# A change to a kernel

A Trainium2 kernel in Tile for eight cores. Each change is traced through the code before it is run; then its result is given, and at the end why.

## The inputs

From the reference program:

~~~python
D_MODEL = 1024
BATCH = 1
SEQ = 256
DEPTH = 1
DEC_BATCH = 1
DEC_SEQ = 1024
PAST_LEN = 128
N_META = 16
GRID_W = 64
HEAD_DIM = 64
ATTN_WIDTH = D_MODEL // 2
N_Q_HEADS = ATTN_WIDTH // HEAD_DIM
N_KV_HEADS = N_Q_HEADS // 4
Q_PER_KV = N_Q_HEADS // N_KV_HEADS
KV_WIDTH = N_KV_HEADS * HEAD_DIM
FOURIER_WIDTH = D_MODEL // 2
N_FOURIER_GROUPS = 4
FOURIER_GROUP = FOURIER_WIDTH // N_FOURIER_GROUPS
D_FF = -(-(8 * D_MODEL) // (3 * 256)) * 256
IN_WIDTH = ATTN_WIDTH + 2 * KV_WIDTH + FOURIER_WIDTH + 2 * D_MODEL
ROPE_AXIS_DIM = HEAD_DIM // 2
ROPE_THETA = 10000.0
Q_BLOCK = 128
EPS = 1e-6
kernel_name = "hybrid_fnet_gqa_axial_rope_encoder"
_drawn_inputs = setup_float32
def setup_float32(seed: int = 0) -> dict:
    key = jax.random.key(0)
    ks = jax.random.split(key, 14)
    def w(k, shape, fan_in, extra=1.0):
        return jax.random.normal(k, shape, jnp.float32) * (fan_in ** -0.5) * extra
    def gain(k, shape):
        return 1.0 + 0.02 * jax.random.normal(k, shape, jnp.float32)
    return {
        "x_prompt": jax.random.normal(ks[0], (BATCH, SEQ, D_MODEL), jnp.float32),
        "x_sample": jax.random.normal(ks[1], (DEC_BATCH, DEC_SEQ, D_MODEL), jnp.float32),
        "meta_tokens": jax.random.normal(ks[2], (N_META, D_MODEL), jnp.float32),
        "norm_mix_g": gain(ks[3], (DEPTH, D_MODEL)),
        "w_in": w(ks[4], (DEPTH, D_MODEL, IN_WIDTH), D_MODEL),
        "q_norm_g": gain(ks[5], (DEPTH, HEAD_DIM)),
        "k_norm_g": gain(ks[6], (DEPTH, HEAD_DIM)),
        "w_attn_o": w(ks[7], (DEPTH, ATTN_WIDTH, D_MODEL), ATTN_WIDTH),
        "w_four_o": w(ks[8], (DEPTH, FOURIER_WIDTH, D_MODEL), FOURIER_WIDTH),
        "w_out": w(ks[9], (DEPTH, D_MODEL, D_MODEL), D_MODEL),
        "norm_ffn_g": gain(ks[10], (DEPTH, D_MODEL)),
        "w_ffn_in": w(ks[11], (DEPTH, D_MODEL, 2 * D_FF), D_MODEL),
        "w_ffn_out": w(ks[12], (DEPTH, D_FF, D_MODEL), D_FF),
        "final_norm_g": gain(ks[13], (D_MODEL,)),
    }
def setup_float32(seed=0):
    import zlib
    import numpy as np
    out = dict(_drawn_inputs(seed))
    spreads = {}
    factors = {'norm_mix_g': 6.827,
     'q_norm_g': 8.0,
     'k_norm_g': 8.0,
     'norm_ffn_g': 4.168,
     'final_norm_g': 2.739}
    for name, (base, spread) in spreads.items():
        noise = np.random.default_rng([zlib.crc32(name.encode()), seed]).standard_normal(out[name].shape)
        drawn = base * np.exp(spread * noise) if base else spread * noise
        out[name] = __import__('jax').numpy.asarray(drawn.astype(out[name].dtype))
    for name, factor in factors.items():
        out[name] = (out[name] * factor).astype(out[name].dtype)
    return out
def setup_inputs():
    return {k: jnp.asarray(v).astype(jnp.bfloat16) for k, v in setup_float32(0).items()}
~~~

## The kernel

This version passes the check below. Parts that the changes do not touch are left out, as marked.

~~~python
import numpy as np
import ml_dtypes
from concourse import mybir
import concourse.bass as bass
from concourse.libnrt import PhysicalAddress, get_dma_mask_from_physical, logical_to_physical_core_id
A8 = ("core_a", "core_b", "hbm")
BF = mybir.dt.bfloat16
F16 = mybir.dt.float16
F32 = mybir.dt.float32
ACT = mybir.ActivationFunctionType
ALU = mybir.AluOpType
AX = mybir.AxisListType
NT = 160
NX = 176
GROUPS = [list(range(8))]
def input_shard_spec():
    return {"x_sample": (None, A8, None), "x_prompt": (None, A8, None), "w_ffn_out": (None, "hbm", None)}
def _consts():
    bf = ml_dtypes.bfloat16
    ident = np.eye(128)
    ones = np.ones((128, 128))
    blk = np.kron(np.eye(2), np.ones((64, 64)))
    cb = np.concatenate([ident, ones, blk], 1).astype(bf)
    d = np.arange(128)
    perm = np.zeros((128, 128))
# ... lines 26 to 31 left out
    rope = np.zeros((8, 128, 2, NX))
# ... lines 33 to 58 left out
def peer(arm, rank):
    lg = arm.logical - arm.logical % 8 + rank
    phys = logical_to_physical_core_id(lg, arm.node_id_4 & 1, trn_type="TRN2")
    pa = PhysicalAddress.from_phys(phys)
    return dict(pid=pa.pnc, routing_id=pa.rid, dma_engine_mask=get_dma_mask_from_physical(arm.pa.phys, phys))
def chunks(n, c):
    return [(i, min(c, n - i)) for i in range(0, n, c)]
def kernel(tc, ins, outs):
# ... lines 67 to 75 left out
    ET = mybir.EngineType
    PE, V, A, G, SP = nc.tensor, nc.vector, nc.scalar, nc.gpsimd, nc.sync
    NA = 96
    NB = 64
    from contextlib import ExitStack
    with ExitStack() as es:
        cp = es.enter_context(tc.tile_pool(name="cp", bufs=1))
        wk = es.enter_context(tc.tile_pool(name="wk", bufs=2))
        pp = es.enter_context(tc.tile_pool(name="pp", bufs=1, space=bass.MemoryType.PSUM))
        wp = es.enter_context(tc.tile_pool(name="wp", bufs=1))
        es.enter_context(tc.manual_schedule(engines={ET.PE, ET.DVE, ET.Activation, ET.Pool, ET.SP}))
        def pA(shape, dt=F32, name="pa", tag="A"):
            return pp.tile(shape, dt, name=name, tag=tag, bufs=2)
        xs = cp.tile([128, 1024], BF, name="xs", tag="xs")
        xp = cp.tile([48, 1024], BF, name="xp", tag="xp")
        cb = cp.tile([128, 3, 128], BF, name="cb")
        cf = cp.tile([128, 5, 128], F16, name="cf")
        gal = cp.tile([32, 128], BF, name="gal")
        V.memset(gal[:], 0.0)
        wz = wk.tile([128, 256], BF, name="wz", bufs=1)
        V.memset(wz[:], 0.0)
        def warm(n):
            pw = pA([128, 256], F32, "pw", "A")
            for _ in range(n):
                PE.matmul(pw[:], lhsT=wz[:, 0:128], rhs=wz[:], start=True, stop=True)
        warm(14)
        SP.dma_start(out=xs[:], in_=ins["x_sample"][0])
        A.dma_start(out=xp[0:32], in_=ins["x_prompt"][0])
        A.dma_start(out=xp[32:48], in_=ins["meta_tokens"][:, :])
        SP.dma_start(out=cb[:], in_=cb_d[:, :].rearrange("p (a b) -> p a b", a=3))
        SP.dma_start(out=cf[:], in_=cf_d[:, :].rearrange("p (a b) -> p a b", a=5))
        for i, nm in enumerate(("norm_mix_g", "norm_ffn_g", "final_norm_g")):
            a = ins[nm][0] if nm != "final_norm_g" else ins[nm]
            G.dma_start(out=gal[8 * i:8 * i + 8], in_=a.rearrange("(k p) -> k p", p=128))
        A.preload_act_table_set("natural_log_exp_and_others")
        ident = cb[:, 0, :]
        ones = cb[:, 1, :]
        blk = cb[:, 2, :]
        perm = cf[:, 0, :]
        identh = cf[:, 3, :]
        swap = cf[:, 4, :]
        w_in = ins["w_in"][0].rearrange("(k p) f -> p k f", p=128)
        w_kv = wp.tile([128, 8, 256], BF, name="w_kv")
        SP.dma_start(out=w_kv[:], in_=w_in[:, :, 512:768])
        for i, nm in enumerate(("q_norm_g", "k_norm_g")):
            SP.dma_start(out=gal[24 + i:25 + i].rearrange("o (h d) -> o h d", h=2), in_=ins[nm][:, :].unsqueeze(1).to_broadcast([1, 2, 64]))
        w_q = wp.tile([128, 8, 512], BF, name="w_q", tag="ring", bufs=7)
        SP.dma_start(out=w_q[:], in_=w_in[:, :, 0:512])
        rope = cp.tile([128, 2, NX], F16, name="rope")
        SP.dma_start(out=rope[:], in_=rope_d[bass.ds(pid, 1)].squeeze(0))
        w_f = wp.tile([128, 8, 512], BF, name="w_f", tag="late2")
        SP.dma_start(out=w_f[:], in_=w_in[:, :, 768:1280])
        eps = cp.tile([128, 1], F32, name="eps")
        V.memset(eps[:], 1e-6)
        mh = cp.tile([128, 2], F32, name="mh")
        V.memset(mh[:], -0.5)
        onef = cp.tile([128, 128], F32, name="onef")
        G.memset(onef[:], 1.0)
        idf = cp.tile([128, 128], F32, name="idf")
        kk = cp.tile([128, 2, NX], F16, name="kk")
        vs = cp.tile([128, 128], BF, name="vs")
        vp = cp.tile([32, 128], BF, name="vp")
        fs = cp.tile([128, 512], BF, name="fs")
        fp = cp.tile([32, 512], BF, name="fp")
        vfm = cp.tile([16, 640], BF, name="vfm")
        kA = cp.tile([128, 8, 2, NT], F16, name="kA", tag="kA")
        vA = cp.tile([128, 8, 128], BF, name="vA")
        vP = cp.tile([32, 8, 128], BF, name="vP")
        fA = cp.tile([128, 8, 512], BF, name="fA", tag="fA")
        fP = cp.tile([32, 8, 512], BF, name="fP", tag="fP")
        vQ = cp.tile([128, 2, 128], BF, name="vQ")
        fQ = cp.tile([128, 2, 512], BF, name="fQ")
        sqd = wk.tile([128, 1024], BF, name="sqd", tag="P")
        sqe = wk.tile([48, 1024], BF, name="sqe", tag="P")
        ssx = cp.tile([128, 2], F32, name="ssx")
        rx = cp.tile([128, 2], F32, name="rx")
        xn = cp.tile([128, 1024], F16, name="xn", tag="xn")
        xpn = cp.tile([48, 1024], F16, name="xpn", tag="xpn")
        V.memset(ssx[:], 1.0)
        A.activation(sqd[:], xs[:], ACT.Square, accum_out=ssx[:, 0:1])
        V.scalar_tensor_tensor(out=sqe[:], in0=xp[:], scalar=1.0, in1=xp[:], op0=ALU.mult, op1=ALU.mult, accum_out=ssx[0:48, 1:2])
        V.tensor_scalar(out=rx[:], in0=ssx[:], scalar1=1.0 / 1024, scalar2=1e-6, op0=ALU.mult, op1=ALU.add)
        G.tensor_tensor(out=rx[:], in0=rx[:], in1=mh[:], op=ALU.pow)
        xT = cp.tile([128, 8, NX], BF, name="xT", tag="xT")
        for hf in range(2):
            ptx = pA([128, 4, 256], BF, "ptx", "S")
            for k in range(4):
                kx = 4 * hf + k
                PE.transpose(ptx[:, k, 0:128], xs[:, kx * 128:(kx + 1) * 128], ident)
                PE.transpose(ptx[:, k, 128:176], xp[:, kx * 128:(kx + 1) * 128], ident[0:48, 0:48])
            A.copy(out=xT[:, 4 * hf:4 * hf + 4], in_=ptx[:, :, 0:NX])
        warm(4)
        g = cp.tile([128, 32], F32, name="g")
        gb = cp.tile([128, 2], F16, name="gb")
        ptg = pA([128, 32], BF, "ptg", "S")
        PE.transpose(ptg[:], gal[:], ident[0:32, 0:32])
        V.tensor_scalar(out=xn[:, 0:512], in0=xs[:, 0:512], scalar1=rx[:, 0:1], scalar2=None, op0=ALU.mult)
        V.tensor_scalar(out=xpn[:, 0:512], in0=xp[:, 0:512], scalar1=rx[0:48, 1:2], scalar2=None, op0=ALU.mult)
        V.tensor_copy(out=g[:], in_=ptg[:])
        V.tensor_scalar(out=xn[:, 512:1024], in0=xs[:, 512:1024], scalar1=rx[:, 0:1], scalar2=None, op0=ALU.mult)
        V.tensor_scalar(out=xpn[:, 512:1024], in0=xp[:, 512:1024], scalar1=rx[0:48, 1:2], scalar2=None, op0=ALU.mult)
        hT = cp.tile([128, 8, NX], F16, name="hT")
        for q in range(4):
            pth = pA([128, 2, 256], F16, "pth", "AT"[q % 2])
            for k in range(2):
                kx = 2 * q + k
                PE.transpose(pth[:, k, 0:128], xn[:, kx * 128:(kx + 1) * 128], identh)
                PE.transpose(pth[:, k, 128:176], xpn[:, kx * 128:(kx + 1) * 128], identh[0:48, 0:48])
            A.activation(hT[:, 2 * q, :], pth[:, 0, 0:NX], ACT.Copy, scale=g[:, 2 * q:2 * q + 1])
            V.tensor_scalar(out=hT[:, 2 * q + 1, :], in0=pth[:, 1, 0:NX], scalar1=g[:, 2 * q + 1:2 * q + 2], scalar2=None, op0=ALU.mult)
        gpm = cp.tile([128, 2], F32, name="gpm")
        V.tensor_copy(out=gb[:], in_=ptg[:, 24:26])
        pgp = pA([128, 2], F32, "pgp", "S")
        qT = cp.tile([128, 4, NT], F16, name="qT")
        ropeg = cp.tile([128, 2, 2, NX], F16, name="ropeg")
        class Rope:
            def __init__(s, src, nb, width, gi, out, tg):
                s.src, s.nb, s.w, s.gi, s.out, s.tg = src, nb, width, gi, out, tg
                t = lambda dt, n: wk.tile([128, nb, width], dt, name=n + "%d" % nb, bufs=1)
                s.sq, s.rs = t(BF, "sqk"), t(F32, "rsk")
                s.qn, s.t1, s.t2 = t(F16, "qn"), t(F32, "t1"), t(F32, "t2")
            def tab(s, i):
                return ropeg[:, s.gi, i, 0:s.w].unsqueeze(1).to_broadcast([128, s.nb, s.w])
            def a_sq(s):
                A.activation(s.sq[:], s.src, ACT.Square)
            def p_sum(s):
                s.ps = pA([128, s.nb, s.w], F32, "psn", s.tg)
                PE.matmul(s.ps[:], lhsT=blk, rhs=s.sq[:], start=True, stop=True)
            def a_rs(s):
                A.activation(s.rs[:], s.ps[:], ACT.Ln, bias=eps[:], scale=1.0 / 64)
                A.activation(s.rs[:], s.rs[:], ACT.Exp, scale=-0.5)
            def v_qn(s):
                V.tensor_tensor(out=s.qn[:], in0=s.src, in1=s.rs[:], op=ALU.mult)
                G.tensor_tensor(out=s.t1[:], in0=s.qn[:], in1=s.tab(0), op=ALU.mult)
            def p_perm(s):
                s.pr = pA([128, s.nb, s.w], F32, "psr", s.tg)
                PE.matmul(s.pr[:], lhsT=perm, rhs=s.qn[:], start=True, stop=True)
            def v_out(s):
                V.tensor_tensor(out=s.t2[:], in0=s.pr[:], in1=s.tab(1), op=ALU.mult)
                V.tensor_tensor(out=s.out, in0=s.t1[:], in1=s.t2[:], op=ALU.add)
        cc_cm = tc.collective(replica_groups=GROUPS, shared_outs=[kA[:], vA[:], vP[:], fA[:], fP[:]], sems=5)
        cc = cc_cm.__enter__()
        w_g = [wp.tile([128, 8, 512], BF, name="w_g%d" % i, tag="ring", bufs=7) for i in range(4)]
        tg = cp.tile([128, 16, NT], BF, name="tg")
        def gates(m0, mn):
            pg = pA([128, 3, NT], F32, "pg", "A")
            for m in range(mn):
                mm = m0 + m
                for k in range(8):
                    PE.matmul(pg[:, m, :], lhsT=w_g[mm // 4][:, k, (mm % 4) * 128:(mm % 4) * 128 + 128], rhs=hT[:, k, 0:NT], start=(k == 0), stop=(k == 7))
            return lambda: A.activation(tg[:, m0:m0 + mn, :], pg[:, 0:mn, :], ACT.Tanh, scale=0.5)
        oT = cp.tile([128, 4, NT], BF, name="oT")
        mm_ = cp.tile([128, 2, 4], F32, name="mm_")
        smS = cp.tile([128, 2, 4, 16], F32, name="smS")
        S, P, PM, PT, st, TT = {}, {}, {}, {}, {}, {}
        def pe_s(p):
            for h in (2 * p, 2 * p + 1):
                S[h] = pA([128, 1024], F32, "S", "S")
            for c in range(2):
                for lo in range(2):
                    PE.matmul(S[2 * p + lo][:, c * 512:c * 512 + 512], lhsT=qT[64 * lo:64 * lo + 64, p, 0:128], rhs=kA[64 * lo:64 * lo + 64, c * 4:c * 4 + 4, (p // 2) ^ lo, 0:128], start=True, stop=True)
        def v_max(h):
            st[h] = wk.tile([128, 8], F32, name="st", bufs=4)
            V.reduce_max(st[h][:, 0:1], S[h][:], axis=AX.X)
            V.tensor_scalar(out=st[h][:, 1:2], in0=st[h][:, 0:1], scalar1=mm_[:, h % 2, h // 2:h // 2 + 1], scalar2=-0.125, op0=ALU.max, op1=ALU.mult)
        def a_exp(h):
            kv, b = h // 4, h % 4
            if b == 0:
                PT[kv] = wk.tile([128, 8, 4, 128], BF, name="PT", bufs=1)
                PM[kv] = wk.tile([128, 4, 16], BF, name="PM")
            P[h] = wk.tile([128, 1024], BF, name="P")
            A.activation(P[h][:], S[h][:], ACT.Exp, bias=st[h][:, 1:2], scale=0.125, accum_out=st[h][:, 2:3])
            A.activation(PM[kv][:, b, :], smS[:, h % 2, h // 2, :], ACT.Exp, bias=st[h][:, 1:2], scale=0.125, accum_out=st[h][:, 3:4])
        def v_norm(h):
            kv, b = h // 4, h % 4
            V.tensor_tensor(out=st[h][:, 4:5], in0=st[h][:, 2:3], in1=st[h][:, 3:4], op=ALU.add)
            V.reciprocal(out=st[h][:, 5:6], in_=st[h][:, 4:5])
            V.tensor_scalar(out=P[h][:], in0=P[h][:], scalar1=st[h][:, 5:6], scalar2=None, op0=ALU.mult)
            G.tensor_scalar(out=PM[kv][:, b, :], in0=PM[kv][:, b, :], scalar1=st[h][:, 5:6], scalar2=None, op0=ALU.mult)
        def pe_t(h):
            TT[h] = pA([128, 8, 128], BF, "TT", "T")
            for c in range(8):
                PE.transpose(TT[h][:, c, :], P[h][:, c * 128:c * 128 + 128], ident)
        def ev_t(h, act):
            kv, b = h // 4, h % 4
            if act:
                A.copy(out=PT[kv][:, 4:8, b, :], in_=TT[h][:, 4:8, :])
            else:
                V.tensor_copy(out=PT[kv][:, 0:4, b, :], in_=TT[h][:, 0:4, :])
        PTm = {}
        def pv_m(kv):
            pm = pA([16, 4, 128], BF, "pm", "T")
            for b in range(4):
                PE.transpose(pm[:, b, :], PM[kv][:, b, :], ident)
            PTm[kv] = wk.tile([16, 4, 128], BF, name="PTm")
            A.copy(out=PTm[kv][:], in_=pm[:])
        def pv_out(kv):
            lo = 64 * kv
            po = pA([128, 2, 128], F32, "po", "A" if kv == 0 else "S")
            for c in range(8):
                for l in range(2):
                    PE.matmul(po[64 * l:64 * l + 64], lhsT=vA[:, c, lo:lo + 64], rhs=PT[kv][:, c].rearrange("p (b l) q -> p l b q", l=2)[:, l], start=(c == 0), stop=False)
            for l in range(2):
                PE.matmul(po[64 * l:64 * l + 64], lhsT=vfm[:, lo:lo + 64], rhs=PTm[kv][:].rearrange("p (b l) q -> p l b q", l=2)[:, l], start=False, stop=True)
            A.copy(out=oT[:, 2 * kv:2 * kv + 2, 0:128], in_=po[:])
        pk = pA([128, 1, NX], F32, "pk", "A")
        for k in range(8):
            PE.matmul(pk[:, 0, :], lhsT=w_kv[:, k, 0:128], rhs=hT[:, k, :], start=(k == 0), stop=(k == 7))
        PE.matmul(pgp[:], lhsT=perm, rhs=gb[:], start=True, stop=True)
        V.tensor_copy(out=gpm[:], in_=pgp[:])
        for i in (1, 0):
            G.tensor_scalar(out=ropeg[:, i, 0, :], in0=rope[:, 0, :], scalar1=g[:, 24 + i:25 + i], scalar2=None, op0=ALU.mult)
            G.tensor_scalar(out=ropeg[:, i, 1, :], in0=rope[:, 1, :], scalar1=gpm[:, i:i + 1], scalar2=None, op0=ALU.mult)
        G.tensor_copy(out=idf[:], in_=ident)
        def q_block(p, b2, b):
            for k in range(8):
                PE.matmul(p[:, b2, :], lhsT=w_q[:, k, 128 * b:128 * b + 128], rhs=hT[:, k, 0:NT], start=(k == 0), stop=(k == 7))
        rk = Rope(pk[:], 1, NX, 1, kk[:, 0:1, :], "T")
        rk.a_sq()
        pv = pA([128, 2, 512], F32, "pv", "S")
        for i, (t0, tn) in enumerate(((0, 128), (128, 48))):
            for k in range(8):
                PE.matmul(pv[0:tn, i, 0:128], lhsT=hT[:, k, t0:t0 + tn], rhs=w_kv[:, k, 128:256], start=(k == 0), stop=(k == 7))
            if i == 0:
                rk.p_sum()
        rk.a_rs()
        rk.v_qn()
        A.copy(out=vs[:], in_=pv[:, 0, 0:128])
        A.copy(out=vp[:], in_=pv[0:32, 1, 0:128])
        A.copy(out=vfm[:, 0:128], in_=pv[32:48, 1, 0:128])
        pq0 = pA([128, 2, NT], F32, "pq", "A")
        q_block(pq0, 0, 0)
        rk.p_perm()
        q_block(pq0, 1, 1)
        rk.v_out()
        psw = pA([128, NX], F32, "psw", "T")
        PE.matmul(psw[:], lhsT=swap, rhs=kk[:, 0, :], start=True, stop=True)
        V.tensor_copy(out=kk[:, 1, :], in_=psw[:])
        RP = "R p f -> S p R f"
        i0 = cc.remote_dma_broadcast_einops(kA[:], kk[:, :, 0:NT], remote_sem=cc.sems[0], repeat="R p a f -> S p R a f")
        i1 = cc.remote_dma_broadcast_einops(vA[:], vs[:], remote_sem=cc.sems[1], repeat=RP)
        i2 = cc.remote_dma_broadcast_einops(vP[:], vp[:], remote_sem=cc.sems[2], repeat=RP)
        for s_, n_, d_ in zip(cc.sems, (i0, i1, i2), (kA, vA, vP)):
            cc.wait_inc(s_, n_, acquire=[d_[:]])
        css = cp.tile([128, 8, 256], F16, name="css", tag="css")
        G.memset(w_g[0][0:1, 0, 0:2], 0.0)
        for i in range(4):
            SP.dma_start(out=w_g[i][:], in_=w_in[:, :, 1280 + 512 * i:1792 + 512 * i])
        SP.dma_start(out=css[:], in_=css_d[bass.ds(pid, 1)].squeeze(0))
        csm = cp.tile([16, 320], F16, name="csm")
        SP.dma_start(out=csm[:], in_=csm_d[bass.ds(pid, 1)].squeeze(0))
        csp = cp.tile([128, 2, 64], F16, name="csp")
        SP.dma_start(out=csp[:], in_=csp_d[bass.ds(pid, 1)].squeeze(0))
        def pe_sm(kv):
            for lo in range(2):
                sm = pA([128, 2, 16], F32, "sm", "T")
                for j in range(2):
                    PE.matmul(sm[:, j, :], lhsT=qT[64 * lo:64 * lo + 64, 2 * kv + j, 0:128], rhs=kk[64 * lo:64 * lo + 64, kv ^ lo, 160:176], start=True, stop=True)
                V.reduce_max(mm_[:, lo, 2 * kv:2 * kv + 2], sm[:], axis=AX.X)
                V.tensor_copy(out=smS[:, lo, 2 * kv:2 * kv + 2], in_=sm[:])
        r0 = Rope(pq0[:], 2, NT, 0, qT[:, 0:2, :], "T")
        r0.a_sq()
        pq1 = pA([128, 2, NT], F32, "pq", "A")
        q_block(pq1, 0, 2)
        r0.p_sum()
        r0.a_rs()
        q_block(pq1, 1, 3)
        r0.v_qn()
        pf0 = pA([128, 512], F32, "pf", "S")
        for k in range(8):
            PE.matmul(pf0[:], lhsT=hT[:, k, 0:128], rhs=w_f[:, k, :], start=(k == 0), stop=(k == 7))
            if k == 1:
                r0.p_perm()
        r0.v_out()
        r1 = Rope(pq1[:], 2, NT, 0, qT[:, 2:4, :], "T")
        r1.a_sq()
        A.copy(out=fs[:], in_=pf0[:])
        r1.p_sum()
        pf1 = pA([128, 256], F32, "pf", "A")
        for k in range(8):
            for l in range(2):
                PE.matmul(pf1[64 * l:64 * l + 48], lhsT=hT[:, k, 128:176], rhs=w_f[:, k, 256 * l:256 * l + 256], start=(k == 0), stop=(k == 7))
        pe_sm(0)
        pe_s(0)
        r1.a_rs()
        v_max(0)
        a_exp(0)
        for l in range(2):
            A.copy(out=fp[:, 256 * l:256 * l + 256], in_=pf1[64 * l:64 * l + 32])
            A.copy(out=vfm[:, 128 + 256 * l:384 + 256 * l], in_=pf1[64 * l + 32:64 * l + 48])
        r1.v_qn()
        r1.p_perm()
        v_max(1)
        r1.v_out()
        i3 = cc.remote_dma_broadcast_einops(fA[:], fs[:], remote_sem=cc.sems[3], repeat=RP)
        i4 = cc.remote_dma_broadcast_einops(fP[:], fp[:], remote_sem=cc.sems[4], repeat=RP)
        w_aof = wp.tile([128, 2, 4, 1024], BF, name="w_aof", tag="late1")
# ... lines 373 to 375 left out
        for s_, n_, d_ in zip(cc.sems[3:], (i3, i4), (fA, fP)):
            cc.wait_inc(s_, n_, acquire=[d_[:]])
        cc_cm.__exit__(None, None, None)
        qP = cp.tile([128, 4, 32], F16, name="qP")
        for kv in range(2):
            for lo in range(2):
                A.dma_start(out=qP[64 * kv:64 * kv + 64].rearrange("p (bb l) q -> p bb l q", l=2)[:, :, lo, :], in_=qT[64 * lo:64 * lo + 64, 2 * kv:2 * kv + 2, 128:160])
        for a in range(4):
            SP.dma_start(out=vQ[32 * a:32 * a + 32, :, :], in_=vP[:].rearrange("p (b a) f -> p b a f", a=4)[:, :, a, :])
        SP.dma_start(out=w_aof[:, 0], in_=ins["w_attn_o"][0].rearrange("(k p) f -> p k f", p=128))
        SP.dma_start(out=w_aof[:, 1], in_=ins["w_four_o"][0].rearrange("(k p) f -> p k f", p=128))
        for a in range(4):
            SP.dma_start(out=fQ[32 * a:32 * a + 32, :, :], in_=fP[:].rearrange("p (b a) f -> p b a f", a=4)[:, :, a, :])
        w_o = wp.tile([128, 8, 1024], BF, name="w_o", tag="late2")
        SP.dma_start(out=w_o[:], in_=ins["w_out"][0].rearrange("(k p) f -> p k f", p=128))
        yT = cp.tile([128, 4, NT], BF, name="yT")
        def fourier_a(j):
            fc = slice(128 * j, 128 * j + 128)
            pf = pA([128, 320], F32, "pfo", "A")
            for c in range(8):
                PE.matmul(pf[:, 0:256], lhsT=fA[:, c, fc], rhs=css[:, c, :], start=(c == 0), stop=False)
            PE.matmul(pf[:, 0:256], lhsT=vfm[:, 128 + 128 * j:256 + 128 * j], rhs=csm[:, 0:256], start=False, stop=True)
            for c in range(2):
                PE.matmul(pf[:, 256:320], lhsT=fQ[:, c, fc], rhs=csp[:, c, :], start=(c == 0), stop=False)
            PE.matmul(pf[:, 256:320], lhsT=vfm[:, 128 + 128 * j:256 + 128 * j], rhs=csm[:, 256:320], start=False, stop=True)
            ab = wk.tile([128, 320], BF, name="ab")
            V.tensor_copy(out=ab[:], in_=pf[:])
            return ab
        def fourier_b(j, ab):
            py = pA([128, NT], F32, "py", "T")
            PE.matmul(py[:, 0:128], lhsT=cf[:, 1, :], rhs=ab[:, 0:128], start=True, stop=False)
            PE.matmul(py[:, 0:128], lhsT=cf[:, 2, :], rhs=ab[:, 128:256], start=False, stop=True)
            PE.matmul(py[:, 128:160], lhsT=cf[:, 1, :], rhs=ab[:, 256:288], start=True, stop=False)
            PE.matmul(py[:, 128:160], lhsT=cf[:, 2, :], rhs=ab[:, 288:320], start=False, stop=True)
            V.tensor_copy(out=yT[:, j, :], in_=py[:])
        class Prompt:
            def __init__(s, kv):
                s.kv, s.lo = kv, 64 * kv
            def s1(s):
                lo = s.lo
                s.S = pA([128, 272], F32, "Sp", "S")
                lq = qP[lo:lo + 64].rearrange("p b q -> p (b q)")
                PE.matmul(s.S[:, 0:256], lhsT=lq, rhs=kA[lo:lo + 64, :, 0, 128:160], start=True, stop=True)
                PE.matmul(s.S[:, 256:272], lhsT=lq, rhs=kk[lo:lo + 64, 0, 160:176], start=True, stop=True)
                s.st = wk.tile([128, 8], F32, name="st", bufs=4)
                V.reduce_max(s.st[:, 0:1], s.S[:], axis=AX.X)
                V.tensor_scalar(out=s.st[:, 1:2], in0=s.st[:, 0:1], scalar1=-0.125, scalar2=None, op0=ALU.mult)
                s.P = wk.tile([128, 272], BF, name="Pp")
                A.activation(s.P[:], s.S[:], ACT.Exp, bias=s.st[:, 1:2], scale=0.125, accum_out=s.st[:, 2:3])
            def s2(s):
                V.reciprocal(out=s.st[:, 3:4], in_=s.st[:, 2:3])
                V.tensor_scalar(out=s.P[:], in0=s.P[:], scalar1=s.st[:, 3:4], scalar2=None, op0=ALU.mult)
                T = pA([128, 3, 128], BF, "Tp", "T")
                PE.transpose(T[:, 0, :], s.P[:, 0:128], ident)
                PE.transpose(T[:, 1, :], s.P[:, 128:256], ident)
                PE.transpose(T[0:16, 2, :], s.P[:, 256:272], ident)
                s.PT = wk.tile([128, 3, 128], BF, name="PTp")
                A.copy(out=s.PT[:, 0:2], in_=T[:, 0:2])
                A.copy(out=s.PT[0:16, 2], in_=T[0:16, 2])
            def s3(s):
                lo = s.lo
                po = pA([128, 2, 32], F32, "pop", "S")
                for c in range(3):
                    for l in range(2):
                        if c < 2:
                            PE.matmul(po[64 * l:64 * l + 64], lhsT=vQ[:, c, lo:lo + 64], rhs=s.PT[:, c, :].rearrange("p (b l q) -> p l b q", l=2, b=2)[:, l], start=(c == 0), stop=False)
                        else:
                            PE.matmul(po[64 * l:64 * l + 64], lhsT=vfm[:, lo:lo + 64], rhs=s.PT[0:16, 2, :].rearrange("p (b l q) -> p l b q", l=2, b=2)[:, l], start=False, stop=True)
                A.copy(out=oT[:, 2 * s.kv:2 * s.kv + 2, 128:160], in_=po[:])
        pr0, pr1 = Prompt(0), Prompt(1)
        for p in range(4):
            a, b = 2 * p, 2 * p + 1
            if p:
                v_max(a)
                ev_t(a - 1, True)
                a_exp(a)
                v_max(b)
                ev_t(a - 1, False)
            if p == 2:
                pv_m(0)
                pv_out(0)
            ta = gates(4 * p, 2)
            v_norm(a)
            a_exp(b)
            pe_t(a)
            if p == 0:
                pe_sm(1)
            ta()
            ta = gates(4 * p + 2, 2)
            if p < 3:
                pe_s(p + 1)
            v_norm(b)
            ta()
            ev_t(a, True)
            ev_t(a, False)
            if p == 3:
                pr0.s1()
                ab0 = fourier_a(0)
            pe_t(b)
        ev_t(7, True)
        ev_t(7, False)
        pr1.s1()
        ab1 = fourier_a(1)
        pr0.s2()
        pv_m(1)
        fourier_b(0, ab0)
        ab2 = fourier_a(2)
        pr1.s2()
        pv_out(1)
        fourier_b(1, ab1)
        pr0.s3()
        ab3 = fourier_a(3)
        pr1.s3()
        fourier_b(2, ab2)
        mg = cp.tile([128, 8, NT], BF, name="mg", tag="mg")
        for i, (m0, mn) in enumerate(chunks(8, 3)):
# ... lines 492 to 497 left out
            if i == 0:
                fourier_b(3, ab3)
            for m in range(mn):
                cs = slice((m0 + m) * 128, (m0 + m) * 128 + 128)
                for k in range(4):
                    PE.matmul(pb_[:, m, :], lhsT=w_fo[:, k, cs], rhs=yT[:, k, :], start=(k == 0), stop=(k == 3))
            t1 = wk.tile([128, 3, NT], BF, name="g1")
            t2 = wk.tile([128, 3, NT], BF, name="g2")
# ... lines 506 to 510 left out
        CH = chunks(11, 2)
        wfi = []
        for j, (m0, mn) in enumerate(CH):
            t = wp.tile([128, 2, 8, 256], BF, name="wfi", tag="ring", bufs=7)
# ... lines 515 to 519 left out
        for j in range(4):
            t = wp.tile([128, 11, 256], BF, name="wf2", tag="ring", bufs=7)
            SP.dma_start(out=t[:], in_=w_f2[:, :, 256 * j:256 * j + 256])
            wf2.append(t)
        x2 = cp.tile([128, 8, NT], F32, name="x2")
        xg2 = cp.tile([128, 8, NT], BF, name="xg2", tag="css")
        sq2 = cp.tile([128, 8, NT], BF, name="sq2", tag="xn")
        px = [pA([128, 3, NT], F32, "px", t) for t in "TSS"]
        CX = chunks(8, 3)
# ... lines 529 to 537 left out
        xr = cp.tile([128, 8, NT], BF, name="xr")
        rr2 = cp.tile([128, 2, NT], F32, name="rr2")
        rt2 = cp.tile([128, 2], F32, name="rt2")
        dg = cp.tile([128, NT], F32, name="dg", tag="dg")
        rcv = {}
        pball = cp.tile([128, 1280], BF, name="pball", tag="kA")
        pb = {}
        for ph, n in ((0, NA), (1, NB)):
            for hf in range(2):
                rcv[ph, hf] = cp.tile([128, 4, n], BF, name="rcv%d%d" % (ph, hf))
                o_ = ph * 768 + hf * 4 * n
                pb[ph, hf] = pball[:, o_:o_ + 4 * n].rearrange("p (m t) -> p m t", m=4)
        acts = cp.tile([128, 11, 2, NT], BF, name="acts", tag="fA")
        def to_partner(cc, dst, src, sem):
            for arm in tc.SwitchCoreId([ET.Pool], n=256):
                p = peer(arm, (arm.logical % 8) ^ 1)
                n = bin(p["dma_engine_mask"]).count("1")
                cc.remote_dma(dst, src, remote_sem=sem, **p)
            cc.wait_inc(sem, n, acquire=[dst])
        def ffn_in(own, j):
# ... lines 558 to 565 left out
            def evac():
                sg = wk.tile([128, 2, NT], BF, name="sg")
                rb = rr2[:, 1 - own, :].unsqueeze(1).to_broadcast([128, mn, NT])
                gn = wk.tile([128, 2, NT], F32, name="gn")
                un = wk.tile([128, 2, NT], BF, name="un")
                V.tensor_tensor(out=gn[:, 0:mn], in0=pg[:, 0:mn], in1=rb, op=ALU.mult)
                A.activation(sg[:, 0:mn], gn[:, 0:mn], ACT.Silu)
                V.tensor_tensor(out=un[:, 0:mn], in0=pu[:, 0:mn], in1=rb, op=ALU.mult)
                V.tensor_tensor(out=acts[:, m0:m0 + mn, 1 - own, :], in0=sg[:, 0:mn], in1=un[:, 0:mn], op=ALU.mult)
            return evac
        CT = ((0, 128), (128, 32))
# ... lines 577 to 596 left out
        sq3 = cp.tile([128, 8, NT], BF, name="sq3", tag="xn")
        xg3 = cp.tile([128, 8, NT], BF, name="xg3", tag="mg")
        x3 = cp.tile([128, 8, NT], F32, name="x3", tag="fP")
        os_ = {0: cp.tile([NA, 1024], BF, name="osa", tag="xs"), 1: cp.tile([NB, 1024], BF, name="osb", tag="xp")}
        oA = wp.tile([NA, 8, 1024], BF, name="oA", tag="late1")
        oB = wp.tile([NB, 8, 1024], BF, name="oB", tag="late2")
        TS = ((0, NA), (NA, NB))
        so = outs[1][0].rearrange("(r p) f -> p r f", p=128)
        with tc.collective(replica_groups=GROUPS, shared_outs=[r_[:] for r_ in rcv.values()] + [oA[:], oB[:]], sems=6, alternate_barrier_sems=True) as cc:
            def to_first(dst, src, sem):
                for arm in tc.SwitchCoreId([ET.Pool], n=256):
                    r = arm.logical % 8
                    cc.remote_dma(dst[:, r, :], src, remote_sem=sem, **peer(arm, 0))
                    if r == 0:
                        n = 0
                        for q in range(8):
                            lg = arm.logical - arm.logical % 8 + q
                            ph = logical_to_physical_core_id(lg, arm.node_id_4 & 1, trn_type="TRN2")
                            n += bin(get_dma_mask_from_physical(ph, arm.pa.phys)).count("1")
                        cc.wait_inc(sem, n, acquire=[dst[:]])
            def out_mm(ph, m0, mn, tag):
                t0, tn = TS[ph]
                hf = m0 // 4
                py = pA([128, mn, 2, tn], F32, "pyo", tag)
                for m in range(mn):
                    mm = m0 + m
                    for k in range(11):
                        PE.matmul(py[:, m], lhsT=wf2[mm // 2][:, k, 128 * (mm % 2):128 * (mm % 2) + 128], rhs=acts[:, k, :, t0:t0 + tn], start=(k == 0), stop=(k == 10))
                def evac():
                    A.copy(out=pb[ph, hf][:, m0 - 4 * hf:m0 - 4 * hf + mn, :], in_=py[:, :, 1, :])
                    V.tensor_tensor(out=x2[:, m0:m0 + mn, t0:t0 + tn], in0=py[:, :, 0, :], in1=x2[:, m0:m0 + mn, t0:t0 + tn], op=ALU.add)
                return evac
            def send(ph, hf):
                to_partner(cc, rcv[ph, hf][:], pb[ph, hf], cc.sems[2 * ph + hf])
            def x3_of(ph, hf):
                t0, tn = TS[ph]
                sl = (slice(None), slice(4 * hf, 4 * hf + 4), slice(t0, t0 + tn))
                xi = V.tensor_tensor(out=x3[sl], in0=x2[sl], in1=rcv[ph, hf][:], op=ALU.add)
                A.activation(sq3[sl], x3[sl], ACT.Square)
                V.tensor_tensor(out=xg3[sl], in0=x3[sl], in1=g[:, 16 + 4 * hf:20 + 4 * hf].unsqueeze(2).to_broadcast([128, 4, tn]), op=ALU.mult)
                return xi
            pss, ptt, uu = {}, {}, {}
            def sum_mm(ph, hf):
                t0, tn = TS[ph]
                if hf == 0:
                    pss[ph] = pA([128, 1], F32, "sst", "T")
                    ptt[ph] = pA([128, 8, 128], BF, "pt", "T")
                    uu[ph] = wk.tile([128, 2], F32, name="ut")
                for k in range(4 * hf, 4 * hf + 4):
                    PE.matmul(pss[ph][0:tn], lhsT=sq3[:, k, t0:t0 + tn], rhs=ones[:, 0:1], start=(k == 0), stop=(k == 7))
                for k in range(4 * hf, 4 * hf + 4):
                    PE.transpose(ptt[ph][0:tn, k, :], xg3[:, k, t0:t0 + tn], ident)
            def finish(ph):
                t0, tn = TS[ph]
                u = uu[ph]
                V.tensor_scalar(out=u[0:tn, 0:1], in0=pss[ph][0:tn], scalar1=1.0 / 1024, scalar2=1e-6, op0=ALU.mult, op1=ALU.add)
                G.tensor_tensor(out=u[0:tn, 1:2], in0=u[0:tn, 0:1], in1=mh[0:tn, 0:1], op=ALU.pow)
                ptf = ptt[ph][0:tn].rearrange("p a b -> p (a b)")
                V.tensor_scalar(out=os_[ph][:, 0:576], in0=ptf[:, 0:576], scalar1=u[0:tn, 1:2], scalar2=None, op0=ALU.mult)
                A.activation(os_[ph][:, 576:1024], ptf[:, 576:1024], ACT.Copy, scale=u[0:tn, 1:2])
# ... lines 657 to 684 left out
            with tc.If(pid == 0):
                st2 = SP.dma_start(out=so[0:NA, 4:8], in_=oA[:, 4:8])
                tc.add_manual_dep(st2.ins, xi.ins.name, mybir.DependencyInfo(mybir.DependencyClass.Sync, mybir.DependencyReason.DATA), reason="behind the exchange")
# ... lines 688 to 694 left out
~~~

## The check

Each version is built for the chip and then run in the instruction-level simulator with its race detector on. The run must end, and the outputs must be finite and agree with the reference within bounds. A version can fail by a data race, a semaphore race, a deadlock, NaN or inf, wrong values, a read of memory that it has not written, or a refusal by the build. The simulator fills memory that was never written with NaN and refuses most reads of bytes that still belong to an earlier tile. Tile gives a tile its slot at its first write; tiles of one tag take their slots in the order in which the code first writes them, while other ready work may be reordered; a deadlock over slots is found when the kernel is built.

## Change 1, to the kernel above

~~~diff
--- before.py
+++ after.py
@@ -98,10 +98,10 @@
             pw = pA([128, 256], F32, "pw", "A")
             for _ in range(n):
                 PE.matmul(pw[:], lhsT=wz[:, 0:128], rhs=wz[:], start=True, stop=True)
-        warm(14)
+        warm(26)
         SP.dma_start(out=xs[:], in_=ins["x_sample"][0])
         A.dma_start(out=xp[0:32], in_=ins["x_prompt"][0])
-        A.dma_start(out=xp[32:48], in_=ins["meta_tokens"][:, :])
+        SP.dma_start(out=xp[32:48], in_=ins["meta_tokens"][:, :])
         SP.dma_start(out=cb[:], in_=cb_d[:, :].rearrange("p (a b) -> p a b", a=3))
         SP.dma_start(out=cf[:], in_=cf_d[:, :].rearrange("p (a b) -> p a b", a=5))
         for i, nm in enumerate(("norm_mix_g", "norm_ffn_g", "final_norm_g")):
@@ -157,23 +157,24 @@
         V.tensor_scalar(out=rx[:], in0=ssx[:], scalar1=1.0 / 1024, scalar2=1e-6, op0=ALU.mult, op1=ALU.add)
         G.tensor_tensor(out=rx[:], in0=rx[:], in1=mh[:], op=ALU.pow)
         xT = cp.tile([128, 8, NX], BF, name="xT", tag="xT")
-        for hf in range(2):
-            ptx = pA([128, 4, 256], BF, "ptx", "S")
+        g = cp.tile([128, 32], F32, name="g")
+        gb = cp.tile([128, 2], F16, name="gb")
+        def raw_t(hf):
+            ptx = pA([128, 4, 256], BF, "ptx", "T")
             for k in range(4):
                 kx = 4 * hf + k
                 PE.transpose(ptx[:, k, 0:128], xs[:, kx * 128:(kx + 1) * 128], ident)
                 PE.transpose(ptx[:, k, 128:176], xp[:, kx * 128:(kx + 1) * 128], ident[0:48, 0:48])
             A.copy(out=xT[:, 4 * hf:4 * hf + 4], in_=ptx[:, :, 0:NX])
-        warm(4)
-        g = cp.tile([128, 32], F32, name="g")
-        gb = cp.tile([128, 2], F16, name="gb")
         ptg = pA([128, 32], BF, "ptg", "S")
         PE.transpose(ptg[:], gal[:], ident[0:32, 0:32])
         V.tensor_scalar(out=xn[:, 0:512], in0=xs[:, 0:512], scalar1=rx[:, 0:1], scalar2=None, op0=ALU.mult)
         V.tensor_scalar(out=xpn[:, 0:512], in0=xp[:, 0:512], scalar1=rx[0:48, 1:2], scalar2=None, op0=ALU.mult)
         V.tensor_copy(out=g[:], in_=ptg[:])
+        V.tensor_copy(out=gb[:], in_=ptg[:, 24:26])
         V.tensor_scalar(out=xn[:, 512:1024], in0=xs[:, 512:1024], scalar1=rx[:, 0:1], scalar2=None, op0=ALU.mult)
         V.tensor_scalar(out=xpn[:, 512:1024], in0=xp[:, 512:1024], scalar1=rx[0:48, 1:2], scalar2=None, op0=ALU.mult)
+        pgp = pA([128, 2], F32, "pgp", "S")
         hT = cp.tile([128, 8, NX], F16, name="hT")
         for q in range(4):
             pth = pA([128, 2, 256], F16, "pth", "AT"[q % 2])
@@ -181,11 +182,13 @@
                 kx = 2 * q + k
                 PE.transpose(pth[:, k, 0:128], xn[:, kx * 128:(kx + 1) * 128], identh)
                 PE.transpose(pth[:, k, 128:176], xpn[:, kx * 128:(kx + 1) * 128], identh[0:48, 0:48])
+            if q == 0:
+                PE.matmul(pgp[:], lhsT=perm, rhs=gb[:], start=True, stop=True)
             A.activation(hT[:, 2 * q, :], pth[:, 0, 0:NX], ACT.Copy, scale=g[:, 2 * q:2 * q + 1])
             V.tensor_scalar(out=hT[:, 2 * q + 1, :], in0=pth[:, 1, 0:NX], scalar1=g[:, 2 * q + 1:2 * q + 2], scalar2=None, op0=ALU.mult)
-        gpm = cp.tile([128, 2], F32, name="gpm")
-        V.tensor_copy(out=gb[:], in_=ptg[:, 24:26])
-        pgp = pA([128, 2], F32, "pgp", "S")
+            if q == 0:
+                gpm = cp.tile([128, 2], F32, name="gpm")
+                V.tensor_copy(out=gpm[:], in_=pgp[:])
         qT = cp.tile([128, 4, NT], F16, name="qT")
         ropeg = cp.tile([128, 2, 2, NX], F16, name="ropeg")
         class Rope:
@@ -216,6 +219,7 @@
         cc_cm = tc.collective(replica_groups=GROUPS, shared_outs=[kA[:], vA[:], vP[:], fA[:], fP[:]], sems=5)
         cc = cc_cm.__enter__()
         w_g = [wp.tile([128, 8, 512], BF, name="w_g%d" % i, tag="ring", bufs=7) for i in range(4)]
+        SP.dma_start(out=w_g[0][:, :, 0:256], in_=w_in[:, :, 1280:1536])
         tg = cp.tile([128, 16, NT], BF, name="tg")
         def gates(m0, mn):
             pg = pA([128, 3, NT], F32, "pg", "A")
@@ -228,15 +232,15 @@
         mm_ = cp.tile([128, 2, 4], F32, name="mm_")
         smS = cp.tile([128, 2, 4, 16], F32, name="smS")
         S, P, PM, PT, st, TT = {}, {}, {}, {}, {}, {}
-        def pe_s(p):
-            for h in (2 * p, 2 * p + 1):
-                S[h] = pA([128, 1024], F32, "S", "S")
+        def pe_s(h):
+            lo, p = h % 2, h // 2
+            S[h] = pA([128, 1024], F32, "S", "S")
             for c in range(2):
-                for lo in range(2):
-                    PE.matmul(S[2 * p + lo][:, c * 512:c * 512 + 512], lhsT=qT[64 * lo:64 * lo + 64, p, 0:128], rhs=kA[64 * lo:64 * lo + 64, c * 4:c * 4 + 4, (p // 2) ^ lo, 0:128], start=True, stop=True)
+                PE.matmul(S[h][:, c * 512:c * 512 + 512], lhsT=qT[64 * lo:64 * lo + 64, p, 0:128], rhs=kA[64 * lo:64 * lo + 64, c * 4:c * 4 + 4, (p // 2) ^ lo, 0:128], start=True, stop=True)
         def v_max(h):
             st[h] = wk.tile([128, 8], F32, name="st", bufs=4)
             V.reduce_max(st[h][:, 0:1], S[h][:], axis=AX.X)
+        def v_nm(h):
             V.tensor_scalar(out=st[h][:, 1:2], in0=st[h][:, 0:1], scalar1=mm_[:, h % 2, h // 2:h // 2 + 1], scalar2=-0.125, op0=ALU.max, op1=ALU.mult)
         def a_exp(h):
             kv, b = h // 4, h % 4
@@ -246,11 +250,14 @@
             P[h] = wk.tile([128, 1024], BF, name="P")
             A.activation(P[h][:], S[h][:], ACT.Exp, bias=st[h][:, 1:2], scale=0.125, accum_out=st[h][:, 2:3])
             A.activation(PM[kv][:, b, :], smS[:, h % 2, h // 2, :], ACT.Exp, bias=st[h][:, 1:2], scale=0.125, accum_out=st[h][:, 3:4])
+        def v_rc(h):
+            V.tensor_tensor(out=st[h][:, 4:5], in0=st[h][:, 2:3], in1=st[h][:, 3:4], op=ALU.add)
+        def v_rr(h):
+            V.reciprocal(out=st[h][:, 5:6], in_=st[h][:, 4:5])
         def v_norm(h):
             kv, b = h // 4, h % 4
-            V.tensor_tensor(out=st[h][:, 4:5], in0=st[h][:, 2:3], in1=st[h][:, 3:4], op=ALU.add)
-            V.reciprocal(out=st[h][:, 5:6], in_=st[h][:, 4:5])
-            V.tensor_scalar(out=P[h][:], in0=P[h][:], scalar1=st[h][:, 5:6], scalar2=None, op0=ALU.mult)
+            V.tensor_scalar(out=P[h][:, 0:640], in0=P[h][:, 0:640], scalar1=st[h][:, 5:6], scalar2=None, op0=ALU.mult)
+            G.tensor_scalar(out=P[h][:, 640:1024], in0=P[h][:, 640:1024], scalar1=st[h][:, 5:6], scalar2=None, op0=ALU.mult)
             G.tensor_scalar(out=PM[kv][:, b, :], in0=PM[kv][:, b, :], scalar1=st[h][:, 5:6], scalar2=None, op0=ALU.mult)
         def pe_t(h):
             TT[h] = pA([128, 8, 128], BF, "TT", "T")
@@ -278,17 +285,15 @@
             for l in range(2):
                 PE.matmul(po[64 * l:64 * l + 64], lhsT=vfm[:, lo:lo + 64], rhs=PTm[kv][:].rearrange("p (b l) q -> p l b q", l=2)[:, l], start=False, stop=True)
             A.copy(out=oT[:, 2 * kv:2 * kv + 2, 0:128], in_=po[:])
+        for i in (1, 0):
+            G.tensor_scalar(out=ropeg[:, i, 0, :], in0=rope[:, 0, :], scalar1=g[:, 24 + i:25 + i], scalar2=None, op0=ALU.mult)
+            G.tensor_scalar(out=ropeg[:, i, 1, :], in0=rope[:, 1, :], scalar1=gpm[:, i:i + 1], scalar2=None, op0=ALU.mult)
         pk = pA([128, 1, NX], F32, "pk", "A")
         for k in range(8):
             PE.matmul(pk[:, 0, :], lhsT=w_kv[:, k, 0:128], rhs=hT[:, k, :], start=(k == 0), stop=(k == 7))
-        PE.matmul(pgp[:], lhsT=perm, rhs=gb[:], start=True, stop=True)
-        V.tensor_copy(out=gpm[:], in_=pgp[:])
-        for i in (1, 0):
-            G.tensor_scalar(out=ropeg[:, i, 0, :], in0=rope[:, 0, :], scalar1=g[:, 24 + i:25 + i], scalar2=None, op0=ALU.mult)
-            G.tensor_scalar(out=ropeg[:, i, 1, :], in0=rope[:, 1, :], scalar1=gpm[:, i:i + 1], scalar2=None, op0=ALU.mult)
         G.tensor_copy(out=idf[:], in_=ident)
-        def q_block(p, b2, b):
-            for k in range(8):
+        def q_block(p, b2, b, ka=0, kb=8):
+            for k in range(ka, kb):
                 PE.matmul(p[:, b2, :], lhsT=w_q[:, k, 128 * b:128 * b + 128], rhs=hT[:, k, 0:NT], start=(k == 0), stop=(k == 7))
         rk = Rope(pk[:], 1, NX, 1, kk[:, 0:1, :], "T")
         rk.a_sq()
@@ -304,10 +309,11 @@
         A.copy(out=vp[:], in_=pv[0:32, 1, 0:128])
         A.copy(out=vfm[:, 0:128], in_=pv[32:48, 1, 0:128])
         pq0 = pA([128, 2, NT], F32, "pq", "A")
-        q_block(pq0, 0, 0)
+        q_block(pq0, 0, 0, 0, 4)
         rk.p_perm()
+        q_block(pq0, 0, 0, 4, 8)
+        rk.v_out()
         q_block(pq0, 1, 1)
-        rk.v_out()
         psw = pA([128, NX], F32, "psw", "T")
         PE.matmul(psw[:], lhsT=swap, rhs=kk[:, 0, :], start=True, stop=True)
         V.tensor_copy(out=kk[:, 1, :], in_=psw[:])
@@ -318,8 +324,9 @@
         for s_, n_, d_ in zip(cc.sems, (i0, i1, i2), (kA, vA, vP)):
             cc.wait_inc(s_, n_, acquire=[d_[:]])
         css = cp.tile([128, 8, 256], F16, name="css", tag="css")
-        G.memset(w_g[0][0:1, 0, 0:2], 0.0)
-        for i in range(4):
+        G.memset(w_g[0][0:1, 0, 256:258], 0.0)
+        SP.dma_start(out=w_g[0][:, :, 256:512], in_=w_in[:, :, 1536:1792])
+        for i in range(1, 4):
             SP.dma_start(out=w_g[i][:], in_=w_in[:, :, 1280 + 512 * i:1792 + 512 * i])
         SP.dma_start(out=css[:], in_=css_d[bass.ds(pid, 1)].squeeze(0))
         csm = cp.tile([16, 320], F16, name="csm")
@@ -351,22 +358,24 @@
         r1.a_sq()
         A.copy(out=fs[:], in_=pf0[:])
         r1.p_sum()
+        pe_sm(0)
+        pe_s(0)
         pf1 = pA([128, 256], F32, "pf", "A")
         for k in range(8):
             for l in range(2):
                 PE.matmul(pf1[64 * l:64 * l + 48], lhsT=hT[:, k, 128:176], rhs=w_f[:, k, 256 * l:256 * l + 256], start=(k == 0), stop=(k == 7))
-        pe_sm(0)
-        pe_s(0)
+        pe_s(1)
         r1.a_rs()
         v_max(0)
+        v_nm(0)
         a_exp(0)
         for l in range(2):
             A.copy(out=fp[:, 256 * l:256 * l + 256], in_=pf1[64 * l:64 * l + 32])
             A.copy(out=vfm[:, 128 + 256 * l:384 + 256 * l], in_=pf1[64 * l + 32:64 * l + 48])
+        raw_t(0)
         r1.v_qn()
         r1.p_perm()
-        v_max(1)
-        r1.v_out()
+        raw_t(1)
         i3 = cc.remote_dma_broadcast_einops(fA[:], fs[:], remote_sem=cc.sems[3], repeat=RP)
         i4 = cc.remote_dma_broadcast_einops(fP[:], fp[:], remote_sem=cc.sems[4], repeat=RP)
         w_aof = wp.tile([128, 2, 4, 1024], BF, name="w_aof", tag="late1")
@@ -413,7 +422,7 @@
                 s.kv, s.lo = kv, 64 * kv
             def s1(s):
                 lo = s.lo
-                s.S = pA([128, 272], F32, "Sp", "S")
+                s.S = pA([128, 272], F32, "Sp", "A")
                 lq = qP[lo:lo + 64].rearrange("p b q -> p (b q)")
                 PE.matmul(s.S[:, 0:256], lhsT=lq, rhs=kA[lo:lo + 64, :, 0, 128:160], start=True, stop=True)
                 PE.matmul(s.S[:, 256:272], lhsT=lq, rhs=kk[lo:lo + 64, 0, 160:176], start=True, stop=True)
@@ -425,7 +434,7 @@
             def s2(s):
                 V.reciprocal(out=s.st[:, 3:4], in_=s.st[:, 2:3])
                 V.tensor_scalar(out=s.P[:], in0=s.P[:], scalar1=s.st[:, 3:4], scalar2=None, op0=ALU.mult)
-                T = pA([128, 3, 128], BF, "Tp", "T")
+                T = pA([128, 3, 128], BF, "Tp", "A")
                 PE.transpose(T[:, 0, :], s.P[:, 0:128], ident)
                 PE.transpose(T[:, 1, :], s.P[:, 128:256], ident)
                 PE.transpose(T[0:16, 2, :], s.P[:, 256:272], ident)
@@ -434,7 +443,7 @@
                 A.copy(out=s.PT[0:16, 2], in_=T[0:16, 2])
             def s3(s):
                 lo = s.lo
-                po = pA([128, 2, 32], F32, "pop", "S")
+                po = pA([128, 2, 32], F32, "pop", "A")
                 for c in range(3):
                     for l in range(2):
                         if c < 2:
@@ -443,49 +452,52 @@
                             PE.matmul(po[64 * l:64 * l + 64], lhsT=vfm[:, lo:lo + 64], rhs=s.PT[0:16, 2, :].rearrange("p (b l q) -> p l b q", l=2, b=2)[:, l], start=False, stop=True)
                 A.copy(out=oT[:, 2 * s.kv:2 * s.kv + 2, 128:160], in_=po[:])
         pr0, pr1 = Prompt(0), Prompt(1)
-        for p in range(4):
-            a, b = 2 * p, 2 * p + 1
-            if p:
-                v_max(a)
-                ev_t(a - 1, True)
-                a_exp(a)
-                v_max(b)
-                ev_t(a - 1, False)
-            if p == 2:
+        for i in range(8):
+            if i < 7:
+                v_max(i + 1)
+            ta = gates(2 * i, 1)
+            v_rc(i)
+            if i < 7:
+                v_nm(i + 1)
+                a_exp(i + 1)
+            v_rr(i)
+            if i:
+                ev_t(i - 1, False)
+            v_norm(i)
+            if i == 0:
+                r1.v_out()
+            if i < 6:
+                pe_s(i + 2)
+            tb = gates(2 * i + 1, 1)
+            ta()
+            if i:
+                ev_t(i - 1, True)
+            if i == 1:
+                pe_sm(1)
+            if i == 4:
                 pv_m(0)
                 pv_out(0)
-            ta = gates(4 * p, 2)
-            v_norm(a)
-            a_exp(b)
-            pe_t(a)
-            if p == 0:
-                pe_sm(1)
-            ta()
-            ta = gates(4 * p + 2, 2)
-            if p < 3:
-                pe_s(p + 1)
-            v_norm(b)
-            ta()
-            ev_t(a, True)
-            ev_t(a, False)
-            if p == 3:
                 pr0.s1()
+            if i == 5:
+                pr0.s2()
+                pr1.s1()
+            if i == 6:
+                pr0.s3()
+                pr1.s2()
+            if i == 7:
+                pr1.s3()
                 ab0 = fourier_a(0)
-            pe_t(b)
+            pe_t(i)
+            tb()
+        pv_m(1)
+        ab1 = fourier_a(1)
         ev_t(7, True)
         ev_t(7, False)
-        pr1.s1()
-        ab1 = fourier_a(1)
-        pr0.s2()
-        pv_m(1)
         fourier_b(0, ab0)
         ab2 = fourier_a(2)
-        pr1.s2()
+        fourier_b(1, ab1)
         pv_out(1)
-        fourier_b(1, ab1)
-        pr0.s3()
         ab3 = fourier_a(3)
-        pr1.s3()
         fourier_b(2, ab2)
         mg = cp.tile([128, 8, NT], BF, name="mg", tag="mg")
         for i, (m0, mn) in enumerate(chunks(8, 3)):
~~~

### Trace

1. The diff, in order.
- `warm(26)`: more dummy matmuls on one tag A tile. The `meta_tokens` load moves to SP.
- `raw_t(hf)`: the raw transposes become a function, `ptx` moves from tag S to T, and it is called around `r1.v_qn()`/`r1.p_perm()`.
- `gb`, `pgp`, `gpm` move earlier; the `perm` matmul sits in trip q == 0. The `ropeg` products move before `pk`.
- `w_g[0]` is loaded in two halves; the memset moves to columns 256:258.
- `pe_s(h)` handles one head. `v_max` splits off `v_nm`; `v_norm` splits off `v_rc`/`v_rr`, and its scaling is shared by V and G.
- `q_block` takes a k range; `rk.p_perm()` goes between the halves.
- `pe_sm(0)`, `pe_s(0)` precede `pf1`. `r1.v_out()` leaves the pre-loop code.
- `Prompt` PSUM tiles move to tag A.
- The main loop runs over heads; `r1.v_out()` runs at i == 0. The tail is reordered.

2. Prologue. `V.tensor_copy(out=gb[:], in_=ptg[:, 24:26])` now precedes the matmul reading `gb`, and `perm` comes from `cf`, loaded by SP. `pgp` and `ptg` each hold one tag S slot; `ptg`'s last reader is that copy. `gpm` is written at q == 0, before the G product reading `gpm[:, i:i + 1]`. `rope` is loaded earlier in the text. Closed.

3. Does `q_block` with halves still accumulate one group? Trips k = 0..3 give `start` at k == 0, and 4..7 give `stop` at 7. Between them `rk.p_perm()` writes `psr`, a tag T tile in another bank, so no `first_mm` touches `pq0`'s bank. `rk.v_out()` follows on V, and `psw` reads `kk[:, 0, :]` after it.

4. `w_g[0]`: columns 0:256 come from 1280:1536 and 256:512 from 1536:1792, together the old 1280:1792. The memset covers columns inside the second half only, and that half's DMA follows it. All columns are written before `gates(0, 1)`.

5. PSUM sizes. `S` is 1024 × 4 = 4096 B, two banks, two slots: four banks. A and T take one bank per slot, two each: eight in all. `ptx` in T is 4 × 256 × 2 = 2048 B, one bank. `Sp` in A is 272 × 4 = 1088 B, `Tp` 768 B, `pop` 256 B. All fit.

6. Could tag T lock up? The writes before the loop run `sm`, `sm`, `ptx`, `psr` (r1), `ptx`, then `TT[0]`. The second `ptx` takes the slot freed by `A.copy(out=xT...)` of the first. `psr` is held until `r1.v_out()` at i == 0, ahead of `pe_t(0)`. At i == 1, `ev_t(0, False)` and `ev_t(0, True)` precede `pe_sm(1)`, so both `sm` tiles find slots; V frees them before `TT[1]`.

7. Tag A in the loop. At i == 4, `ta()` frees the first `pg`, while the second is held until `tb()`. `po`, then `Sp`, pass through the other slot: `po` ends with `A.copy(out=oT...)` and `Sp` with the Exp, both before `tb()` on A. Slots come from a free pool, so the held slot is not demanded. Trips 5, 6 and 7 behave the same, with `Tp`, `Sp`, `pop`, `pfo` each evacuated before `tb()`.

8. Tag S: `pe_s(2)` at i == 0 needs `S[0]` freed; `v_max(0)` and `a_exp(0)` precede the loop. At i == 3, `pe_s(5)` needs `S[3]`, read by `v_max(3)` and `a_exp(3)` at i == 2. `P[h]` has two slots: `a_exp(2)` at i == 1 needs `P[0]` freed, and `pe_t(0)` ended trip 0. `PT[1]` is first written by `ev_t(4, ...)` at i == 5, after `pv_out(0)` at i == 4. For `st`, four buffers cover two heads plus two prompts at most.

9. `v_norm`: V scales 0:640 and G 640:1024 of `P[h]`, disjoint SBUF columns, legal for G; `pe_t` reads both after. `v_rc` reads `st` columns 2 and 3, written by `a_exp(i)` one trip earlier.

10. Who writes `qT`? `r0` has `out = qT[:, 0:2, :]` and `r1` has `out = qT[:, 2:4, :]`, written only by `V.tensor_tensor(out=s.out, ...)` in `v_out`. Question: does every reader of blocks 2 and 3 come after `r1.v_out()` in its new place, `if i == 0: r1.v_out()`? `pe_s(4)` is issued at i == 2 and `pe_sm(1)` at i == 1, both after it.

11. The remaining reader is the `qP` gather: `A.dma_start(out=qP[64 * kv:...]..., in_=qT[64 * lo:64 * lo + 64, 2 * kv:2 * kv + 2, 128:160])`. It stands right after `cc_cm.__exit__`, ahead of `class Prompt` and the loop. For kv = 0 it reads blocks 0:2, written by `r0.v_out()`. For kv = 1 it reads `qT[:, 2:4, 128:160]` for lo = 0 and 1.
Before the change `r1.v_out()` stood before `i3`, so the gather followed it. Now both kv = 1 DMAs are traced first. A dependency is drawn from the accesses already traced: no earlier writer of these bytes exists, so the DMAs get no wait on `v_out`. The later `v_out` becomes a write after read and waits for the DMAs instead. So on every schedule the DMAs read bytes not yet written.

12. Could anything else fill those bytes? `qT` has its own default tag in `cp` with `bufs=1`, so no earlier tile used the slot, and no memset of `qT` is printed. Lines 373 to 375 are left out; they are unchanged and stood after `r1.v_out()` in the passing version, so a producer hidden there would be duplicate work; the printed lines show none. The bytes are the simulator's NaN fill. Their destination is `qP[64:128]`, read by `pr1.s1()` as `lq`, for the scores of kv head 1 and `oT[:, 2:4, 128:160]`.

13. Does the later write turn this into a race instead? `r1.v_out()` is ordered behind the DMA by the tracked write-after-read, so the two accesses are ordered, in the wrong direction. No cycle arises either: the gather waits for nothing that `v_out` produces, and `v_out` needs only `p_perm` and `t1`.

14. The tail: `pv_m(1)` precedes `ev_t(7, ...)` but reads only `PM[1]`, complete after `v_norm(7)`; `pv_out(1)` follows both evacuations. `pm` uses the T slot that `TT[7]` does not hold. `_consts` and `ffn_in` are left out in part and untouched.

15. Weighing. Slots, banks and the split stages hold. One fault is certain: the kv = 1 `qP` gather reads `qT[:, 2:4, 128:160]` before its only writer, which now sits in trip i == 0. The forecast is a read of never-written memory.

Verdict before the run: it reads memory that it has not written, or goes out of bounds (chance of passing: 4 in 100).

### Result

The version read memory that it had not written, or went out of bounds.

~~~text
concourse.bass_interp.WorkerFailure: Worker process crashed during simulation: 1 (exit code 1), 2 (exit code 1), 3 (exit code 1), 4 (exit code 1), 5 (exit code 1), 6 (exit code 1), 7 (exit code 1), 8 (exit code 1)
Worker 1 raised RuntimeError: Attempt to read data for sbuf tensor qT_239 (id: 44) accessed memory that's uninitialized
(The other workers' errors are in this exception's `raised`, and on stderr.)
~~~

## Trying a fix

Steps 10 and 11 of the trace already found this: the uninitialized SBUF tensor `qT_239` is `qT`, whose blocks 2:4 the kv = 1 gather into `qP` reads before `r1.v_out()`, moved to trip i == 0, writes them. A repair must trace the gather after that write; moving the gather keeps the change's later `r1.v_out()`.

~~~diff
--- before.py
+++ after.py
@@ -387,7 +387,4 @@
         cc_cm.__exit__(None, None, None)
         qP = cp.tile([128, 4, 32], F16, name="qP")
-        for kv in range(2):
-            for lo in range(2):
-                A.dma_start(out=qP[64 * kv:64 * kv + 64].rearrange("p (bb l) q -> p bb l q", l=2)[:, :, lo, :], in_=qT[64 * lo:64 * lo + 64, 2 * kv:2 * kv + 2, 128:160])
         for a in range(4):
             SP.dma_start(out=vQ[32 * a:32 * a + 32, :, :], in_=vP[:].rearrange("p (b a) f -> p b a f", a=4)[:, :, a, :])
@@ -490,4 +487,8 @@
             pe_t(i)
             tb()
+            if i == 0:
+                for kv in range(2):
+                    for lo in range(2):
+                        A.dma_start(out=qP[64 * kv:64 * kv + 64].rearrange("p (bb l) q -> p bb l q", l=2)[:, :, lo, :], in_=qT[64 * lo:64 * lo + 64, 2 * kv:2 * kv + 2, 128:160])
         pv_m(1)
         ab1 = fourier_a(1)
~~~

At the end of trip 0 both `v_out` calls have been traced, so the four gathers wait for their writers. The first reader of `qP` is `pr0.s1()` at i == 4, after all four. The A queue now waits there for V's `r1.v_out()`, which needs nothing A issues later, so no cycle arises. No tile or slot is added. The main risk is a race in the reordered loop that the first fault hid; the walk through tags A, S and T found no slot deadlock. Chance of passing: 86 in 100.

The patched version passed the check.

The run confirms that all four gathers, traced at the end of trip 0, follow `r1.v_out()` and precede `pr0.s1()`, and that the forecast's risk of a hidden race did not show; the patched version was not run on a chip. The patch cures the fault. It gives up the early gather: the kv = 0 pair, whose blocks `r0.v_out()` had already written, now waits in the A queue behind trip 0 as well. By the code, only the kv = 1 pair had to move.

## Why change 1 failed

The deciding rule comes from the code's order: Tile draws a dependency only on accesses already traced, so a read must be traced after its writer. The pass bears this out, since the patch moves the gather alone.

In the passing kernel `r1.v_out()` preceded the gather. On a chip the DMA would copy whatever SBUF held into `qP[64:128]`, giving wrong prompt queries for kv head 1: real harm by the code, not run.

The trace in hindsight. The forecast was right, and step 11 decided it; steps 12 and 13 ruled out another printed writer and a race. Step 6 lists only the last tag T writes before the loop, "`sm`, `sm`, `ptx`, `psr` (r1), `ptx`": just before the `sm` pair `r1.p_sum()` writes a tag T `psn`, which is freed by `r1.a_rs()`; the step's conclusion is unaffected. Step 10 names `pe_s(4)` at i == 2 and `pe_sm(1)` at i == 1, which the code confirms. Step 12 touches the left-out lines 373 to 375 and does not rest on them. Step 13 is false in saying that `v_out` needs only `p_perm` and `t1`: it also reads `s.tab(1)`, a part of `ropeg` that G's products fill well before; no cycle follows from it. The trace named no second fault. The patched version's pass supports its closing of slots, banks and the split stages, as it changes only the gather's place.

To carry over. When a change moves a producer call such as `r1.v_out()` later in a Tile kernel, list every reader of the slice it writes, DMA gathers between the old and new place included, and check that each is still traced after it.
